# A change to a kernel

A Trainium2 kernel in raw Bass. Each change is traced through the code before it is run; then its result is given, and at the end why.

## The inputs

From the reference program:

~~~python
D_MODEL = 2048
BATCH = 1
SEQ = 256
DEPTH = 2
N_MIXERS = 2
N_GLA_LAYERS = (DEPTH + 1) // 2
N_FOX_LAYERS = DEPTH // 2
GLA_HEADS = 4
GLA_KEY_DIM = D_MODEL // 2
GLA_VAL_DIM = D_MODEL
GLA_HEAD_K = GLA_KEY_DIM // GLA_HEADS
GLA_HEAD_V = GLA_VAL_DIM // GLA_HEADS
GLA_GATE_RANK = 16
GLA_GATE_TEMP = 16.0
GLA_CHUNK = 64
GLA_IN = 2 * GLA_KEY_DIM + 2 * GLA_VAL_DIM + GLA_GATE_RANK
FOX_HEAD_DIM = 128
FOX_HEADS = D_MODEL // FOX_HEAD_DIM
FOX_BLOCK = 128
FOX_IN = 4 * D_MODEL + FOX_HEADS
D_FF = ((8 * D_MODEL + 2) // 3 + 255) // 256 * 256
RMS_EPS = 1e-6
kernel_name = "hybrid_gla_fox_interleaved"
_drawn_inputs = setup_inputs
def setup_inputs(seed: int = 0) -> dict:
    key = jax.random.key(seed)
    ks = jax.random.split(key, 17)
    f32 = jnp.float32
    def nrm(k, shape, scale):
        return jax.random.normal(k, shape, f32) * scale
    D = D_MODEL
    return {
        "x": nrm(ks[0], (BATCH, SEQ, D), 1.0),
        "norm_mix": 1.0 + nrm(ks[1], (DEPTH, D), 0.02),
        "norm_ffn": 1.0 + nrm(ks[2], (DEPTH, D), 0.02),
        "gla_w_in": nrm(ks[3], (N_GLA_LAYERS, D, GLA_IN), D ** -0.5),
        "gla_w_g2": nrm(ks[4], (N_GLA_LAYERS, GLA_GATE_RANK, GLA_KEY_DIM), GLA_GATE_RANK ** -0.5),
        "gla_b_g2": nrm(ks[5], (N_GLA_LAYERS, GLA_KEY_DIM), 0.02),
        "gla_o_gain": 1.0 + nrm(ks[6], (N_GLA_LAYERS, GLA_HEAD_V), 0.02),
        "gla_w_o": nrm(ks[7], (N_GLA_LAYERS, GLA_VAL_DIM, D), GLA_VAL_DIM ** -0.5),
        "fox_w_in": nrm(ks[8], (N_FOX_LAYERS, D, FOX_IN), D ** -0.5),
        "fox_b_f": 1.0 + nrm(ks[9], (N_FOX_LAYERS, FOX_HEADS), 0.1),
        "fox_q_gain": 1.0 + nrm(ks[10], (N_FOX_LAYERS, FOX_HEAD_DIM), 0.02),
        "fox_k_gain": 1.0 + nrm(ks[11], (N_FOX_LAYERS, FOX_HEAD_DIM), 0.02),
        "fox_w_o": nrm(ks[12], (N_FOX_LAYERS, D, D), D ** -0.5),
        "ffn_w_gate": nrm(ks[13], (DEPTH, D, D_FF), D ** -0.5),
        "ffn_w_up": nrm(ks[14], (DEPTH, D, D_FF), D ** -0.5),
        "ffn_w_down": nrm(ks[15], (DEPTH, D_FF, D), D_FF ** -0.5),
    }
def setup_inputs(seed=0):
    import zlib
    import numpy as np
    out = dict(_drawn_inputs(seed))
    spreads = {}
    factors = {'norm_ffn': 3.019,
     'gla_b_g2': 8.0,
     'gla_o_gain': 4.389,
     'fox_b_f': 36.2,
     'fox_q_gain': 32.992,
     'fox_k_gain': 34.592}
    for name, (base, spread) in spreads.items():
        noise = np.random.default_rng([zlib.crc32(name.encode()), seed]).standard_normal(out[name].shape)
        drawn = base * np.exp(spread * noise) if base else spread * noise
        out[name] = __import__('jax').numpy.asarray(drawn.astype(out[name].dtype))
    for name, factor in factors.items():
        out[name] = (out[name] * factor).astype(out[name].dtype)
    return out
~~~

## The kernel

This version passes the check below. Parts that the changes do not touch are left out, as marked.

~~~python
from contextlib import ExitStack
import numpy as np
import concourse.bass as bass
from concourse import mybir
F32 = mybir.dt.float32
F32R = mybir.dt.float32r
U32 = mybir.dt.uint32
ALU = mybir.AluOpType
ACT = mybir.ActivationFunctionType
AX = mybir.AxisListType
P = 128
Q = 32
SLOTS = 4
KC_CHUNK = 2
N = 512
TB = 2
# ... lines 17 to 19 left out
class Lin:
# ... lines 21 to 30 left out
    def v(self):
        return self.base if self.reg is None else self.reg * self.per + self.base
# ... lines 33 to 39 stand in the diff
    CH = KC // KC_CHUNK
    DFF = w_gate.shape[2]
# ... lines 42 to 49 stand in the diff
    FPH = GF // GH
    HD = P
    FH = D // HD
    QT = KD // N
    assert S == TB * P and HV == N and HD == P and R == FH == 16
    C = {}
    c = 0
    for name, chunks in (("gla_in", (2 * QT + 2 * DT) * CH), ("gla_o", DT * CH), ("ffn0", 2 * FT * CH),
                         ("down0", DT * HCH), ("fox_in", 4 * DT * CH), ("fox_o", DT * CH),
                         ("ffn1", 2 * FT * CH), ("down1", DT * HCH)):
        C[name] = c
# ... lines 61 to 107 left out
    with ctx:
        def sb(name, shape, dt=F32):
            return ctx.enter_context(nc.sbuf_tensor(name, shape, dt))
        def sem(name):
            return ctx.enter_context(nc.semaphore(name))
# ... lines 113 to 115 left out
        sb("pad", [P, (-(-(-nc.sbuf_base // 32) * 32)) % ALIGN // 4])
# ... lines 117 to 123 left out
        xt_hi = sb("xt_hi", [P, KC, S], F32R)
        xt_lo = sb("xt_lo", [P, KC, S], F32R)
# ... lines 126 to 133 left out
        gcol = sb("gcol", [P, 84])
        b_f = sb("b_f", [FH, 1])
# ... lines 136 to 151 left out
        def at(name, shape, offset, dt=F32):
# ... lines 153 to 155 left out
        K = 1024
# ... lines 157 to 161 left out
        x_raw = at("x_turned_raw", [P, KC, S], 32 * K)
# ... lines 163 to 172 left out
        NW = Q + R
        NCOLS = KC * NW + P - NW
        wn = at("gla_wn", [P, NCOLS], 54 * K)
# ... lines 176 to 179 left out
        w_g2 = at("gla_w_g2", [2 * Q + R, KD], 78 * K)
        w_g2s = at("gla_w_g2_split", [2 * Q + R, KD], 86 * K, F32R)
        nrS = at("gla_narrow_split", [2 * Q + R, S], 90 * K, F32R)
        nrT = at("gla_narrow_T", [R, S], 91 * K)
        narrow_low = at("narrow_low", [R, S], 84 * K)
        ac = at("gla_ac", [P, GH, P], 86 * K)
# ... lines 186 to 191 left out
        fwn = at("fox_wn", [P, NCOLS], 64 * K)
# ... lines 193 to 198 left out
        def over(name, shape, address, dt=F32):
# ... lines 200 to 220 left out
        c_dram = nc.dram_tensor("minus_c", [FH, S], F32, kind="Internal").ap()
        acc = ctx.enter_context(nc.psum_tensor("acc", [P, 2, TB, N], F32))
        tp = ctx.enter_context(nc.psum_tensor("tp", [P, 4, S], F32))
        wk = ctx.enter_context(nc.psum_tensor("wk", [P, 2, N], F32))
        wk4 = wk[:, :, :].rearrange("p b (f t) -> p (b f) t", t=S)
        landed = [sem(f"chunk_landed_{s}") for s in range(SLOTS)]
        hi_done, lo_done, chunk_used = sem("hi_done"), sem("lo_done"), sem("chunk_used")
        x_landed = [sem(f"x_landed_{t}") for t in range(DT)]
        half_landed = [sem(f"x_turned_half_landed_{h}") for h in range(CH)]
        half_hi, half_lo = sem("x_half_hi"), sem("x_half_lo")
        rows_summed, last_stored = sem("last_rows_summed"), sem("last_rows_stored")
        gains_landed, small_landed = sem("gains_landed"), sem("small_landed")
# ... lines 233 to 239 stand in the diff
        gate_done = sem("gate_done")
        out_stored = sem("out_stored")
# ... lines 242 to 248 stand in the diff
        e_done, u_done, l_done, la_done, b_done = (sem("exp_done"), sem("u_done"), sem("ln_done"),
                                                   sem("log_gate_done"), sem("running_sum_done"))
# ... lines 251 to 274 left out
        GAIN_MIX0, GAIN_MIX1, GAIN_FFN0, GAIN_FFN1, GAIN_O, BIAS_G, GAIN_QK = 0, 16, 32, 48, 64, 68, 76
        @block.sync
        def _(sp):
            def load(src, row, col, c, j, kept=0):
                slot = j % SLOTS
                wait(sp, lo_done, c + (j - SLOTS + 1 + kept))
                sp.dma_start(
                    raw[:, slot, :].rearrange("p (k n) -> p k n", n=N),
                    src[row:row + KC_CHUNK * P, bass.ds(col, N) if not isinstance(col, int) else slice(col, col + N)]
                    .rearrange("(k p) n -> p k n", p=P)).then_inc(landed[slot], 16)
# ... lines 285 to 289 left out
            def swiglu(layer, c_up, c_down):
# ... lines 291 to 296 left out
                for i in range(DT // 2):
                    for n, (kind, t, j) in enumerate(ORDER[layer][i]):
                        load(w_down[layer], j * KC_CHUNK * P, i * (2 * N) + t * N, Lin(c_down + 2 * HCH * i), n,
                             int(n >= SLOTS and ORDER[layer][i][n - SLOTS][:2] == ("seven", 0)))
            def load_half(h):
                s = slice(h * KC_CHUNK, (h + 1) * KC_CHUNK)
                sp.dma_start(x_raw[:, s, :], x_turned[:, s, :]).then_inc(half_landed[h], 16)
            def load_x(t):
# ... lines 305 to 311 stand in the diff
                    load_half(h)
                for t in x_before.get(j, ()):
                    load_x(t)
                load(gla_w_in[0], j % CH * KC_CHUNK * P, j // CH * N, Lin(C["gla_in"]), j)
            project(gla_w_in[0], 2 * N, 2 * QT + 2 * DT - 2, C["gla_in"] + 2 * CH)
            project(gla_w_o[0], 0, DT, C["gla_o"])
            swiglu(0, C["ffn0"], C["down0"])
            project(fox_w_in[0], 0, 3 * DT, C["fox_in"])
# ... lines 320 to 327 left out
        def _(pe):
# ... lines 329 to 337 left out
            def tile(pair, c, off, hi, lo, chunks=CH, turn_n=None, mid=None, before=None, ready=None,
                     rows_first=False, second=ident, first=None):
                for j in range(chunks):
# ... lines 341 to 345 left out
                    if j == 4:
                        if turn_n is not None:
                            turn(turn_n, second)
                        if mid is not None:
                            mid()
                    if j == 6 and turn_n is not None:
# ... lines 352 to 359 stand in the diff
                    if rows_first and j == chunks - 1:
                        order = [(r, b) for b in range(TB) for r in range(KC_CHUNK)]
                    for r, b in order:
                        k = j * KC_CHUNK + r
                        wh = w_hi[:, slot, r * N:(r + 1) * N]
                        wl = w_lo[:, slot, r * N:(r + 1) * N]
                        o = acc[:, pair, b, :]
                        xh, xl = hi[:, k, b * P:(b + 1) * P], lo[:, k, b * P:(b + 1) * P]
# ... lines 368 to 372 left out
                    last.then_inc(chunk_used, 1)
# ... lines 374 to 377 left out
            def seven_products(c, n, j, step, first, last, ends, layer):
# ... lines 379 to 383 left out
                pe.wait_ge(lo_done, c + n + 1)
# ... lines 385 to 390 left out
                three(acc[:, 0, 0, :], ht_hi[:, k + 1, block0], ht_lo[:, k + 1, block0], w_hi[:, a, lower],
                      w_lo[:, a, lower], False, ends).then_inc(chunk_used, 1)
                pe.wait_ge(lo_done, c + n + 2)
                three(acc[:, 1, 0, :], s_hi[i][:, jj, 3, :], s_lo[i][:, jj, 3, :], w_hi[:, b, lower],
                      w_lo[:, b, lower], first, False).then_inc(chunk_used, 1)
# ... lines 396 to 405 left out
            def gate_up(layer, c_up, i):
# ... lines 407 to 410 left out
                for n, (kind, t, j) in enumerate(ORDER_GU):
                    a = (c.base + n) % SLOTS
                    if kind == "seven" and t == 0:
# ... lines 414 to 416 left out
                        wait(pe, lo_done, c + (n + 1))
# ... lines 418 to 421 left out
                        three(acc[:, 0, 0, :], xt_hi[:, k + 1, block0], xt_lo[:, k + 1, block0], w_hi[:, a, lower],
                              w_lo[:, a, lower], False, last).then_inc(chunk_used, 1)
                        wait(pe, lo_done, c + (n + 2))
# ... lines 425 to 428 left out
                        three(acc[:, 1, 0, :], s_high[:, 3, :], s_low[:, 3, :], w_hi[:, b, lower],
                              w_lo[:, b, lower], first, False).then_inc(chunk_used, 1)
# ... lines 431 to 437 left out
                    elif kind == "one":
                        wait(pe, lo_done, c + (n + 1))
# ... lines 440 to 446 left out
                        last.then_inc(chunk_used, 1)
            def down(c, layer, ready):
                for pp in range(DT // 2):
                    c0 = c + pp * 2 * HCH
                    for n, (kind, t, j) in enumerate(ORDER[layer][pp]):
# ... lines 452 to 459 left out
                        slot = (c0 + n) % SLOTS
                        pe.wait_ge(lo_done, c0 + n + 1)
# ... lines 462 to 474 left out
                        last.then_inc(chunk_used, 1)
            def narrow_product(hl, which):
                pe.wait_ge(narrow_lo, which + 1)
# ... lines 478 to 482 left out
            def rstd_row(which):
                pe.wait_ge(diag_made, which + 1)
# ... lines 485 to 489 left out
            def out_and_ffn(c_o, g_o, c_up, g_up, c_down, g_down, second):
# ... lines 491 to 501 left out
                down(c_down, int(g_down is None), g_up + FT)
# ... lines 503 to 505 left out
            pe.wait_ge(ident_made, 1)
# ... lines 507 to 528 stand in the diff
                pe.matmul(wk[:, 1, 0:TB], flip[:, :], rstd[:, 0, :], start=True, stop=True).then_inc(rstd_flipped, 1)
            levels = ["diag", "far"] + list(LEVELS)
            def z_product(half):
                pe.wait_ge(nr_split, 3)
                pe.wait_ge(g2_lo, 1)
# ... lines 534 to 578 left out
            jobs[slots[first + 2]] = lambda: (turn(Lin(gy), flip), o_product(2))
            jobs[slots[first + 3]] = lambda: (turn(Lin(gy + 1), flip), o_product(3))
# ... lines 581 to 587 stand in the diff
                if (t, 2) in jobs:
                    jobs[t, 2]()
            out_and_ffn(C["gla_o"], G["gla_o"], C["ffn0"], G["ffn0"], C["down0"], G["down0"], flip)
            tile(0, Lin(C["fox_in"]), 0, xt_hi, xt_lo, turn_n=Lin(G["down0"] + DT - 1))
            tile(1, Lin(C["fox_in"]), CH, xt_hi, xt_lo)
            narrow_product(fwn_hl, 1)
            tile(0, Lin(C["fox_in"]), 2 * CH, xt_hi, xt_lo, mid=lambda: rstd_row(1))
            tile(1, Lin(C["fox_in"]), 3 * CH, xt_hi, xt_lo)
            with pe.Fori(2, DT) as i:
                for t in range(2):
                    tile(t, Lin(C["fox_in"], 2 * CH, i), t * CH, xt_hi, xt_lo)
# ... lines 599 to 621 left out
            def pv(g):
                pe.wait_ge(pT_done, 4 * g + 4)
                pe.wait_ge(fv_done, DT)
                if g == 0:
                    pe.wait_ge(max_done, FH)
# ... lines 627 to 643 left out
            jobs[slots[first + 9]] = lambda: (pe.wait_ge(pT_done, FH), turn(Lin(fy)), pv(1))
# ... lines 645 to 652 left out
        def _(ac):
# ... lines 654 to 658 left out
            def hi(c, j):
                slot = (c.base + j) % SLOTS
                cj = c + j
                wait(ac, landed[slot], cj.rounds() * 16 + 16)
                wait(ac, chunk_used, cj + (1 - SLOTS))
                nc.scalar.activation(w_hi[:, slot, :], raw[:, slot, :], ACT.Copy).then_inc(hi_done, 1)
# ... lines 665 to 701 left out
            def down(c, layer, events):
                for pp in range(DT // 2):
                    c0 = c + pp * 2 * HCH
                    for n, (kind, t, j) in enumerate(ORDER[layer][pp]):
                        if (kind, t) == ("seven", 1):
                            slot = (c0 + n) % SLOTS
                            ac.wait_ge(landed[slot], (c0 + n) // SLOTS * 16 + 16)
                            ac.wait_ge(chunk_used, c0 + n + 1 - SLOTS)
                            nc.scalar.activation(w_hi[:, slot, N:2 * N], raw[:, slot, N:2 * N],
                                                 ACT.Copy).then_inc(hi_done, 1)
# ... lines 712 to 716 left out
            def gate_up(layer, c_up, i, silu, turn):
                c = gate_chunk(c_up, i)
                for n, (kind, t, j) in enumerate(ORDER_GU):
                    if (kind, t) == ("seven", 1):
                        slot = (c.base + n) % SLOTS
                        wait(ac, landed[slot], (c + n).rounds() * 16 + 16)
                        wait(ac, chunk_used, c + (n + 1 - SLOTS))
                        nc.scalar.activation(w_hi[:, slot, N:2 * N], raw[:, slot, N:2 * N],
                                             ACT.Copy).then_inc(hi_done, 1)
# ... lines 726 to 743 left out
            def squares(n, norm, t):
                src = stage[:, :, :] if n is not None else xres[:, :, t * N:(t + 1) * N]
# ... lines 746 to 762 left out
            def turn_h(layer, n, t):
                wait(ac, moved, (t + (layer * FT + 1)) * 256)
                dst = ht_hi[:, bass.ds(t.v * 4, 4), :] if t.reg is not None else ht_hi[:, 4 * t.base:4 * t.base + 4, :]
# ... lines 766 to 776 left out
            def scaled(dst, pair, used, scale, func, done, free=None):
                wait(ac, chunk_used, used)
# ... lines 779 to 784 left out
            def narrow_split(src, hl, which):
                ac.wait_ge(narrow_landed[which], 16)
                nc.scalar.activation(hl[:, :], src[:, :], ACT.Copy).then_inc(narrow_hi, 1)
            def narrow_read(which):
                ac.wait_ge(narrow_mm, which + 1)
                nc.scalar.activation(narrow[:, :], wk[0:R, 0, 0:S], ACT.Copy)
                nc.scalar.activation(narrow_low[:, :], wk[Q:Q + R, 0, 0:S], ACT.Copy).then_inc(narrow_out, 1)
            def out_and_ffn(c_o, g_o, c_up, g_up, c_down, g_down, norm, first, first_turn, after):
# ... lines 793 to 798 left out
                def silu(i):
                    count = i if isinstance(i, int) else 0
                    reg = i is not None and not isinstance(i, int)
                    wait(ac, chunk_used, Lin(c_up + CH, 2 * CH, i) if reg else Lin(c_up + (2 * count + 1) * CH))
# ... lines 803 to 830 left out
                if not layer:
                    gain = GAIN_MIX1
                    done = DONE[layer]
                    for t, pp, n in ((0, 0, done[0] + 6), (1, 1, 6), (2, 1, done[1] + 6)):
# ... lines 835 to 855 stand in the diff
                    k = KC_CHUNK * h + kk
                    last = nc.scalar.activation(xt_hi[:, k, :], x_raw[:, k, :], ACT.Copy,
                                                scale=gcol[:, GAIN_MIX0 + k:GAIN_MIX0 + k + 1])
                last.then_inc(half_hi, 1)
            ac.wait_ge(gains_landed, 16)
            c0 = Lin(C["gla_in"])
# ... lines 862 to 870 left out
            def stage_qk(t):
                ac.wait_ge(chunk_used, C["gla_in"] + (t + 1) * CH)
                if t:
                    ac.wait_ge(qk_turned, t)
                for b in range(TB):
                    scale = (qrstd if t < QT else grstd)[:, b:b + 1]
# ... lines 877 to 883 stand in the diff
                for f in range(4):
                    ff = 4 * half + f
                    last = nc.scalar.activation(absz[:, ff, :], wk4[:, f, :], ACT.Abs,
                                                bias=gcol[:, BIAS_G + ff:BIAS_G + ff + 1])
# ... lines 888 to 934 left out
                if (t, 2) in jobs:
                    jobs[t, 2]()
# ... lines 937 to 945 stand in the diff
                            squares(None, 0, tt)
                else:
                    tile(c0, t * CH, lambda: empty(t - 1), None, jobs.get((t, 1)))
            out_and_ffn(C["gla_o"], G["gla_o"], C["ffn0"], G["ffn0"], C["down0"], G["down0"], 1,
                        lambda: empty(2 * QT + 2 * DT - 1), lambda: turn_y(gy + 3, 3, GAIN_O), 2)
            cf = C["fox_in"]
            def raw_squares(t):
                wait(ac, chunk_used, Lin(cf + (t.base + 1) * CH, t.per * CH, t.reg))
# ... lines 954 to 970 left out
            def scale_k(t):
                ac.wait_ge(fqk_turned, t + 1)
                if t == DT:
                    link(nc.scalar.activation(gqk[:, :], gcol[:, GAIN_QK:GAIN_QK + 1], ACT.Copy,
                                              scale=gcol[:, GAIN_QK + DT:GAIN_QK + DT + 1]))
                s = fqk[:, 4 * t:4 * t + 4, :]
                nc.scalar.activation(s, s, ACT.Copy, scale=gqk[:, 0:1]).then_inc(k_scaled, 1)
            tile(Lin(cf), 0, lambda: squares(G["down0"] + 3, 2, 3),
                 lambda: turn_x(G["down0"] + 3, GAIN_MIX1, 3))
# ... lines 980 to 986 stand in the diff
                link(nc.scalar.activation(fz[:, 1, :], fz[:, 0, :], ACT.Abs))
                link(nc.scalar.activation(fz[:, 2, :], fz[:, 1, :], ACT.Exp, scale=-1.0))
# ... lines 989 to 1007 left out
            def prob_read(h0):
                for h in (h0, h0 + 1):
                    ac.wait_ge(prob_turned, h + 1)
                    src = tp[:, 2 * (h % 2):2 * (h % 2) + 2, :].rearrange("p a t -> p (a t)")
                    nc.scalar.activation(pT[:, h, :], src[:, 0:3 * P], ACT.Copy).then_inc(pT_done, 1)
# ... lines 1013 to 1037 left out
        def _(ve):
# ... lines 1039 to 1043 left out
            def lo(c, j):
                slot = (c.base + j) % SLOTS
                wait(ve, hi_done, c + (j + 1))
                nc.vector.tensor_tensor(w_lo[:, slot, :], raw[:, slot, :], w_hi[:, slot, :].bitcast(F32),
                                        ALU.subtract).then_inc(lo_done, 1)
# ... lines 1049 to 1072 left out
            def add_x(n, m, pair, used, t, saved):
                ve.wait_ge(chunk_used, used)
# ... lines 1075 to 1090 left out
            def swap_h(n, first, count):
# ... lines 1092 to 1095 left out
                src = stage[:, :, :].rearrange("p b (k c) -> p b k c", c=P)
                dst = hraw[:, :, :].rearrange("p k (b t) -> p b k t", t=P)
# ... lines 1098 to 1102 left out
            def squares_h(n):
                wait(ve, staged, n + 1)
                dst = ht_sq.rearrange("p j (k b c) -> p b k j c", b=TB, c=Q)
# ... lines 1106 to 1114 left out
            def sums(layer, i):
                src = hraw[:, :, :].rearrange("p i (j r b c) -> p r b j i c", r=KC_CHUNK, b=TB, c=Q)
                a11, a12, a21, a22 = (src[:, r, b] for b in range(TB) for r in range(KC_CHUNK))
                dst = s_raw[i][:, :, :, :].rearrange("p j d (i c) -> p d j i c", c=Q)
# ... lines 1119 to 1123 left out
                nc.vector.tensor_tensor(dst[:, 3], a12, dst[:, 1], ALU.subtract).then_inc(sum_raw, 1)
            def later_sums(layer, i, c_down):
                s = slice(4 * i, 4 * i + 4)
                ve.wait_ge(chunk_used, c_down)
# ... lines 1128 to 1131 left out
                src = h_pair.rearrange("p (j r) (b t) -> p j r b t", r=KC_CHUNK, t=P)
                a11, a12, a21, a22 = (src[:, :, r, b, :] for b in range(TB) for r in range(KC_CHUNK))
                dst = s_raw[i]
# ... lines 1135 to 1137 left out
                nc.vector.tensor_tensor(dst[:, :, 3, :], a12, dst[:, :, 1, :], ALU.subtract).then_inc(sum_raw, 1)
# ... lines 1139 to 1143 left out
            def x_sums(layer):
                for h, raw_ in enumerate(xs_raw):
# ... lines 1146 to 1149 left out
                    src = hraw[:, 0:size, :].rearrange("p (j r) (b t) -> p j r b t", r=KC_CHUNK, t=P)
# ... lines 1151 to 1165 left out
            def gate_up(layer, c_up, i, hidden, turn, swap):
# ... lines 1167 to 1169 left out
                for n, (kind, t, j) in enumerate(ORDER_GU):
# ... lines 1171 to 1189 left out
                    if (kind, t) == ("seven", 1):
                        wait(ve, hi_done, c + (n + 1))
                        nc.vector.tensor_tensor(w_lo[:, a, N:2 * N], raw[:, a, N:2 * N],
                                                w_hi[:, a, N:2 * N].bitcast(F32), ALU.subtract).then_inc(lo_done, 1)
# ... lines 1194 to 1206 left out
                    if n == 15:
# ... lines 1208 to 1215 left out
                        wait(ve, chunk_used, c + GATE_ENDS)
# ... lines 1217 to 1255 left out
            def down(c, layer, events):
                for pp in range(DT // 2):
                    c0 = c + pp * 2 * HCH
                    for n, (kind, t, j) in enumerate(ORDER[layer][pp]):
# ... lines 1260 to 1263 left out
                        elif (kind, t) == ("seven", 1):
                            slot = (c0 + n) % SLOTS
                            ve.wait_ge(hi_done, c0 + n + 1)
                            nc.vector.tensor_tensor(w_lo[:, slot, N:2 * N], raw[:, slot, N:2 * N],
                                                    w_hi[:, slot, N:2 * N].bitcast(F32),
                                                    ALU.subtract).then_inc(lo_done, 1)
# ... lines 1270 to 1291 left out
            def narrow_split(src, hl, which):
                ve.wait_ge(narrow_hi, which + 1)
# ... lines 1294 to 1296 left out
            def sum_narrow(which):
                ve.wait_ge(narrow_out, which + 1)
                nc.vector.tensor_tensor(narrow[:, :], narrow[:, :], narrow_low[:, :],
                                        ALU.add).then_inc(narrow_sum, 1)
                ve.wait_ge(narrow_sum, which + 1)
            def out_and_ffn(c_o, g_o, c_up, g_up, c_down, g_down, m, norm, first, first_turn, saved):
# ... lines 1303 to 1311 left out
                def hidden(i):
                    wait(ve, chunk_used, Lin(c_up + (i.base + 1) * 2 * CH, i.per * 2 * CH, i.reg))
# ... lines 1314 to 1332 left out
                def hidden_joined(i):
                    end = gate_chunk(c_up, i)
                    wait(ve, chunk_used, end)
# ... lines 1336 to 1379 left out
                    swapped(g_down + t, pp, (5, 6, 7, 8) if t % 2 else range(n + 1, n + 5))
                    events[spot(pp, n + 9)] = lambda t=t: turn_x(g_down + t, GAIN_MIX1, t, hraw)
# ... lines 1382 to 1387 stand in the diff
                    k = KC_CHUNK * h + kk
                    last = nc.vector.scalar_tensor_tensor(
                        out=xt_lo[:, k, :], in0=x_raw[:, k, :],
                        scalar=gcol[:, GAIN_MIX0 + k:GAIN_MIX0 + k + 1], in1=xt_hi[:, k, :].bitcast(F32),
                        op0=ALU.mult, op1=ALU.subtract)
                last.then_inc(half_lo, 1)
            def swap_qk(t, first, count):
# ... lines 1395 to 1397 left out
                src = stage[:, :, :].rearrange("p b (k c) -> p b k c", c=P)
                dst = (qT if t < QT else kT)[:, f:f + 4, :].rearrange("p k (b t) -> p b k t", t=P)
# ... lines 1400 to 1406 left out
            def rstd_diagonal(norm):
# ... lines 1408 to 1411 left out
                for b in range(TB):
                    scale = grstd[:, b:b + 1] if norm == 0 else rstd[:, norm, b:b + 1]
                    last = nc.vector.tensor_scalar(diag[:, b, :], ident[:, :], scale, None, ALU.mult)
                last.then_inc(diag_made, 1)
            def narrow_T_read():
                sum_narrow(0)
# ... lines 1418 to 1424 stand in the diff
                nc.vector.tensor_tensor(nrS[2 * Q:2 * Q + R, :], nrT[:, :], nrS[0:R, :].bitcast(F32),
                                        ALU.subtract).then_inc(nr_split, 1)
                ve.wait_ge(g2_hi, 1)
                s = slice(Q, Q + R)
                nc.vector.tensor_tensor(w_g2s[s, :], w_g2[s, :], w_g2s[s, :].bitcast(F32), ALU.subtract).then_inc(g2_lo, 1)
# ... lines 1430 to 1481 left out
            def keep(m):
# ... lines 1483 to 1486 left out
                if m:
                    src = wk[:, 0, :].rearrange("p (h t) -> p h t", h=GH)
# ... lines 1489 to 1497 left out
                for b in range(TB):
                    dst = a0[:, :, 0:P] if b == 0 else a1[:, :, :]
# ... lines 1500 to 1528 left out
            def after(t):
                if (t, 2) in jobs:
# ... lines 1531 to 1536 stand in the diff
                    narrow_split(wn, wn_hl, 0)
# ... lines 1538 to 1540 left out
            out_and_ffn(C["gla_o"], G["gla_o"], C["ffn0"], G["ffn0"], C["down0"], G["down0"], 4, 1,
                        lambda: after(2 * QT + 2 * DT - 1), lambda: turn_y(gy + 3, 3, GAIN_O), 0)
            cf = C["fox_in"]
            def swap_heads(t, first):
                if first == 0:
                    ve.wait_ge(fqk_staged, t + 1)
                src = stage[:, :, :].rearrange("p b (k c) -> p b k c", c=P)
                dst = fqk[:, 4 * t:4 * t + 4, :].rearrange("p k (b t) -> p b k t", t=P)
# ... lines 1549 to 1562 left out
            def fz_read():
# ... lines 1564 to 1566 left out
                nc.vector.tensor_scalar(fz[:, 0, :], fz[:, 1, :], b_f[:, 0:1], None, ALU.add).then_inc(narrow_T, 1)
# ... lines 1568 to 1598 left out
            def reciprocals():
                ve.wait_ge(prob_done, FH)
# ... lines 1601 to 1631 left out
            def last_x(t, used):
                ve.wait_ge(chunk_used, used)
# ... lines 1634 to 1642 left out
            for b in range(TB):
# ... lines 1644 to 1646 left out
                else:
                    ve.wait_ge(chunk_used, C["down1"] + DT * HCH)
# ... lines 1649 to 1651 left out
        def _(po):
            chain = [0]
            def link(ins):
                ins.then_inc(pool_chain, 1)
                chain[0] += 1
                po.wait_ge(pool_chain, chain[0])
            def rsqrt(out_, v, size, tmp, done):
# ... lines 1659 to 1664 left out
                nc.gpsimd.tensor_tensor(out_, y, t, ALU.mult).then_inc(done, 1)
            def x_rstd(norm):
                po.wait_ge(squared, DT * (norm + 1))
# ... lines 1668 to 1671 left out
            def move(layer, t):
                n = G[f"ffn{layer}"] + t
                po.wait_ge(turned, n + 1)
                po.wait_ge(tp_hi, n)
                po.wait_ge(tp_lo, n)
                if t == 0:
                    po.wait_ge(x_sum_raw, layer + 1)
                elif t <= EARLY:
                    po.wait_ge(sum_raw, layer * SETS[0] + t)
                for i in range(4):
                    for j in range(4):
                        po.dma_start(hraw[Q * j:Q * j + Q, i, :], ht_sq[Q * i:Q * i + Q, j, :]).then_inc(moved, 16)
            def save(n, t):
                po.wait_ge(staged, n + 1)
                nc.gpsimd.tensor_copy(xres[:, :, t * N:(t + 1) * N], stage[:, :, :]).then_inc(x_saved, 1)
            link(nc.gpsimd.memset(ident[:, :], 0.0))
            nc.gpsimd.affine_select(out=ident[:, :], in_=ident[:, :], compare_op=ALU.not_equal, fill=1.0, base=0,
                                    pattern=[[-1, P]], channel_multiplier=1).then_inc(ident_made, 1)
# ... lines 1690 to 1698 stand in the diff
            for m, w in enumerate(LEVELS[:-1]):
                v = masks[:, m, :].rearrange("p (g w) -> p g w", w=w)
# ... lines 1701 to 1712 left out
            po.wait_ge(b_done, 1)
            nc.gpsimd.tensor_tensor(dec[:, :, 0:P], bT[:, :, P - 1:P].to_broadcast([P, GF, P]), bT[:, :, 0:P],
                                    ALU.subtract).then_inc(d_done, 1)
            for m, h in enumerate(LEVELS):
                po.wait_ge(fac_done, m + 1)
# ... lines 1718 to 1725 left out
            for h in range(GH):
                po.wait_ge(o_out, h + 1)
# ... lines 1728 to 1730 left out
            x_rstd(1)
            for t in range(FT):
# ... lines 1733 to 1740 stand in the diff
                                    pattern=[[-1, P]], channel_multiplier=1).then_inc(neg_made, 1)
            def head_scales(t):
                po.wait_ge(head_sum, t + 1)
                rsqrt(hrstd[:, :], hsum[:, :], HD, [psc[:, k, :] for k in range(3)], pool_chain)
                chain[0] += 1
                po.wait_ge(pool_chain, chain[0])
                nc.gpsimd.tensor_tensor(hscale[:, :].rearrange("p (b h) -> p b h", h=4),
                                        hrstd[:, :].rearrange("p (b h) -> p b h", h=4),
                                        rstd[:, 2, :].unsqueeze(2).to_broadcast([P, TB, 4]),
                                        ALU.mult).then_inc(head_rstd, 1)
# ... lines 1751 to 1756 left out
            po.wait_ge(narrow_T, 2)
            po.wait_ge(l_done, 2)
# ... lines 1759 to 1763 left out
            po.wait_ge(c_ready, 1)
            po.dma_start(c_dram, fz[:, 1, :]).then_inc(c_stored, 16)
            for g in range(DT):
                head_scales(4 + g)
                if g == 0:
                    po.wait_ge(c_stored, 16)
                spread_bias(g)
            po.wait_ge(bias_landed, 16 * DT)
            last_half = bias[:, :, P:S]
            nc.gpsimd.affine_select(out=last_half, in_=last_half, compare_op=ALU.is_ge, fill=NEG, base=0,
                                    pattern=[[0, FH], [-1, P]], channel_multiplier=1).then_inc(bias_ready, 1)
# ... lines 1775 to 1779 left out
            for t in range(DT - 1):
                po.wait_ge(staged, G["ffn1"] + FT + t + 1)
# ... lines 1782 to 1789 stand in the diff
    from concourse import mybir as _mybir
    from concourse.bass_utils import run_bass_kernel_spmd as _run
# ... lines 1792 to 1794 left out
    laid = dict(inputs)
    x = _np.asarray(inputs["x"])[0]
    turned = _np.concatenate([x[:P], x[P:][::-1]]).T
    laid["x_turned"] = turned.reshape(-1, P, x.shape[0]).transpose(1, 0, 2)
# ... lines 1799 to 1804 stand in the diff
        args.append(nc.dram_tensor(f"in_{name}_dram", a.shape, _mybir.dt.from_np(a.dtype), kind="ExternalInput").ap())
    args.append(nc.dram_tensor("out_0_dram", inputs["x"].shape, _mybir.dt.float32, kind="ExternalOutput").ap())
    build(nc, *args)
    r = _run(nc, [arrays], core_ids=[0])
    return r.results[0]["out_0_dram"]
~~~

## The check

Each version is built for the chip and then run in the instruction-level simulator with its race detector on. The run must end, and the outputs must be finite and agree with the reference within bounds. A version can fail by a data race, a semaphore race, a deadlock, NaN or inf, wrong values, a read of memory that it has not written, or a refusal by the build. The simulator fills memory that was never written with NaN and refuses most reads of bytes that still belong to an earlier tile.

## Change 1, to the kernel above

~~~diff
--- before.py
+++ after.py
@@ -33,7 +33,8 @@
 def wait(eng, sem, count):
     if count.reg is not None or count.base > 0:
         eng.wait_ge(sem, count.v)
-def build(nc, x, x_turned, gains, gla_w_in, gla_w_g2, gla_w_o, fox_w_in, fox_b_f, fox_w_o, w_gate, w_up, w_down, out):
+def build(nc, x, x_turned, gains, gla_narrow, fox_narrow, gla_w_g2, fox_b_f, gla_w_in, gla_w_o, fox_w_in, fox_w_o, w_gate, w_up,
+          w_down, out):
     S, D = x.shape[1], x.shape[2]
     KC = D // P
     DT = D // N
@@ -42,8 +43,8 @@
     FT = DFF // N
     HC = DFF // P
     HCH = HC // KC_CHUNK
-    R = gla_w_g2.shape[1]
-    KD = gla_w_g2.shape[2]
+    R = P // 8
+    KD = gla_w_g2.shape[1]
     GF = KD // P
     HV = N
     GH = D // HV
@@ -233,7 +234,6 @@
         narrow_landed = [sem("gla_narrow_landed"), sem("fox_narrow_landed")]
         flip_made, rstd_flipped, grstd_ready = sem("flip_made"), sem("rstd_flipped"), sem("gla_rstd_ready")
         ident_made, masks_made, consts_made = sem("ident_made"), sem("masks_made"), sem("consts_made")
-        pad_made = sem("narrow_pad_made")
         staged, turned, tp_hi, tp_lo = sem("staged"), sem("turned"), sem("tp_hi_read"), sem("tp_lo_read")
         squared, x_saved, rstd_ready = sem("squared"), sem("x_saved"), sem("rstd_ready")
         pool_chain, dve_chain, act_chain = sem("pool_chain"), sem("dve_chain"), sem("act_chain")
@@ -242,7 +242,7 @@
         narrow_hi, narrow_lo, narrow_mm, narrow_out = (sem("narrow_hi"), sem("narrow_lo"), sem("narrow_mm"),
                                                        sem("narrow_out"))
         narrow_sum, nr_split = sem("narrow_summed"), sem("narrow_T_split")
-        g2_zero, g2_hi, g2_lo = sem("w_g2_pad_made"), sem("w_g2_high"), sem("w_g2_low")
+        split_zero, g2_hi, g2_lo = sem("narrow_split_zeroed"), sem("w_g2_high"), sem("w_g2_low")
         row_done, narrow_T = sem("rstd_row_done"), sem("narrow_T_ready")
         diag_made = sem("rstd_diagonal_made")
         z_mm, z_abs, z_min = sem("z_product"), sem("z_abs"), sem("z_min")
@@ -305,7 +305,7 @@
                 s = slice(t * N, (t + 1) * N)
                 sp.dma_start(xres[:, :, s], x[0, :, s].rearrange("(b p) n -> p b n", p=P)) \
                     .then_inc(x_landed[t], 16)
-            half_before = {0: (0,), 1: (1,), 2: (2,), 3: (3,), 4: (4,), 5: (5,6,7)}
+            half_before = {1: (1,), 2: (2,), 3: (3,), 4: (4,), 5: (5, 6, 7)}
             x_before = {5: (0,), 6: (1,), 7: (2,), 8: (3,)}
             for j in range(2 * CH):
                 for h in half_before.get(j, ()):
@@ -352,8 +352,8 @@
                         wait(pe, tp_hi, turn_n + 1)
                         wait(pe, tp_lo, turn_n + 1)
                     slot = (c.base + off + j) % SLOTS
-                    if first is not None and j == 0:
-                        first(slot)
+                    if first is not None and j < 2:
+                        first(j, slot)
                         continue
                     wait(pe, lo_done, c + (off + j + 1))
                     order = [(r, b) for r in range(KC_CHUNK) for b in range(TB)]
@@ -507,22 +507,24 @@
             warm_up(20)
             pe.wait_ge(flip_made, 1)
             def first_halves(j):
-                if j:
+                if j > 1:
                     pe.wait_ge(half_hi, j + 1)
                     pe.wait_ge(half_lo, j + 1)
-            def first_chunk(slot):
+            def first_chunks(j, slot):
                 blocks = [(r, b) for r in range(KC_CHUNK) for b in range(TB)]
                 wh, wl = ([w[:, slot, r * N:(r + 1) * N] for r in range(KC_CHUNK)] for w in (w_hi, w_lo))
-                pe.wait_ge(half_hi, 1)
-                pe.wait_ge(hi_done, C["gla_in"] + 1)
+                xh, xl = ([[t[:, KC_CHUNK * j + r, b * P:(b + 1) * P] for b in range(TB)] for r in range(KC_CHUNK)]
+                          for t in (xt_hi, xt_lo))
+                pe.wait_ge(half_hi, j + 1)
+                pe.wait_ge(hi_done, C["gla_in"] + j + 1)
                 for r, b in blocks:
-                    pe.matmul(acc[:, 0, b, :], xt_hi[:, r, b * P:(b + 1) * P], wh[r], start=(r == 0), stop=False)
-                pe.wait_ge(half_lo, 1)
+                    pe.matmul(acc[:, 0, b, :], xh[r][b], wh[r], start=(j == 0 and r == 0), stop=False)
+                pe.wait_ge(half_lo, j + 1)
                 for r, b in blocks:
-                    pe.matmul(acc[:, 0, b, :], xt_lo[:, r, b * P:(b + 1) * P], wh[r], start=False, stop=False)
-                pe.wait_ge(lo_done, C["gla_in"] + 1)
+                    pe.matmul(acc[:, 0, b, :], xl[r][b], wh[r], start=False, stop=False)
+                pe.wait_ge(lo_done, C["gla_in"] + j + 1)
                 for r, b in blocks:
-                    last = pe.matmul(acc[:, 0, b, :], xt_hi[:, r, b * P:(b + 1) * P], wl[r], start=False, stop=False)
+                    last = pe.matmul(acc[:, 0, b, :], xh[r][b], wl[r], start=False, stop=False)
                 last.then_inc(chunk_used, 1)
             def flip_rstd():
                 pe.wait_ge(rstd_ready, 1)
@@ -581,7 +583,7 @@
             jobs[slots[first + 4]] = lambda: turn(Lin(gy + 2), flip)
             for t in range(2 * QT + 2 * DT):
                 tile(t % 2, Lin(C["gla_in"]), t * CH, xt_hi, xt_lo, mid=jobs.get((t, 1)),
-                     before=first_halves if t == 0 else None, first=first_chunk if t == 0 else None)
+                     before=first_halves if t == 0 else None, first=first_chunks if t == 0 else None)
                 if t == 0:
                     narrow_product(wn_hl, 0)
                     flip_rstd()
@@ -835,21 +837,17 @@
                         events[spot(pp, n)] = lambda t=t: squares(g_down + t, after, t)
                         events[spot(pp, n + 6)] = lambda t=t: turn_x(g_down + t, GAIN_MIX1, t, hraw)
                 down(c_down, layer, events)
-            def load_narrow(dst, src, which):
-                ac.wait_ge(pad_made, 1 + which)
-                ac.dma_start(dst[:, 0:KC * NW].rearrange("p (k r) -> p k r", r=NW)[:, :, 0:R],
-                             src.rearrange("(k p) r -> p k r", p=P)).then_inc(narrow_landed[which], 16)
+            def load_half(h):
+                s = slice(h * KC_CHUNK, (h + 1) * KC_CHUNK)
+                ac.dma_start(x_raw[:, s, :], x_turned[:, s, :]).then_inc(half_landed[h], 16)
             ac.dma_start(gcol[:, :], gains).then_inc(gains_landed, 16)
+            load_half(0)
             ac.wait_ge(consts_made, 1)
             link(nc.scalar.activation(act[:, 0, 0:2], nhalf[:, 0:2], ACT.Copy))
-            def small_loads(j):
-                if j == 2:
-                    load_narrow(wn, gla_w_in[0][:, 2 * KD + 2 * D:2 * KD + 2 * D + R], 0)
-                elif j == 3:
-                    ac.wait_ge(g2_zero, 1)
-                    for q in range(3):
-                        ac.dma_start(w_g2[q * Q:q * Q + R, :], gla_w_g2[0]).then_inc(small_landed, 16)
-                    ac.dma_start(b_f[:, :], fox_b_f.rearrange("a h -> h a")).then_inc(small_landed, 16)
+            def small_loads():
+                ac.dma_start(wn[:, :], gla_narrow).then_inc(narrow_landed[0], 16)
+                ac.dma_start(w_g2[:, :], gla_w_g2).then_inc(small_landed, 16)
+                ac.dma_start(b_f[:, :], fox_b_f).then_inc(small_landed, 16)
             def half_x(h):
                 ac.wait_ge(half_landed[h], 16)
                 for kk in range(KC_CHUNK):
@@ -877,7 +875,7 @@
                     last = nc.scalar.activation(stage[:, b, :], acc[:, t % 2, b, :], ACT.Copy, scale=scale)
                 last.then_inc(qk_staged, 1)
             def gate_weights():
-                ac.wait_ge(small_landed, 64)
+                ac.wait_ge(small_landed, 32)
                 nc.scalar.activation(w_g2s[:, :], w_g2[:, :], ACT.Copy).then_inc(g2_hi, 1)
             def z_read(half):
                 ac.wait_ge(z_mm, half + 1)
@@ -937,9 +935,11 @@
             for t in range(2 * QT + 2 * DT):
                 if t == 0:
                     for j in range(CH):
-                        half_x(j)
+                        if j:
+                            half_x(j)
                         hi(c0, j)
-                        small_loads(j)
+                        if j == 2:
+                            small_loads()
                         if j == CH - 1:
                             narrow_split(wn, wn_hl, 0)
                         for tt in {6: (0,), 7: (1, 2, 3)}.get(j, ()):
@@ -980,7 +980,7 @@
             ac.wait_ge(rstd_ready, 3)
             ac.wait_ge(x_saved, 2 * DT)
             ac.wait_ge(chunk_used, C["fox_in"])
-            load_narrow(fwn, fox_w_in[0][:, 3 * D:3 * D + FH], 1)
+            ac.dma_start(fwn[:, :], fox_narrow).then_inc(narrow_landed[1], 16)
             ac.wait_ge(turned, G["down0"] + DT)
             def forget():
                 ac.wait_ge(narrow_T, 2)
@@ -1382,6 +1382,12 @@
                 down(c_down, layer, events)
             ve.wait_ge(gains_landed, 16)
             c0 = Lin(C["gla_in"])
+            def first_high():
+                ve.wait_ge(half_landed[0], 16)
+                for k in range(KC_CHUNK):
+                    last = nc.vector.tensor_scalar(xt_hi[:, k, :], x_raw[:, k, :],
+                                                   gcol[:, GAIN_MIX0 + k:GAIN_MIX0 + k + 1], None, ALU.mult)
+                last.then_inc(half_hi, 1)
             def half_x(h):
                 ve.wait_ge(half_hi, h + 1)
                 for kk in range(KC_CHUNK):
@@ -1418,7 +1424,7 @@
                 ve.wait_ge(row_done, 1)
                 nc.vector.tensor_tensor(nrT[:, :], narrow[:, :], wk[0:R, 1, 0:S], ALU.mult).then_inc(narrow_T, 1)
                 ve.wait_ge(narrow_T, 1)
-                ve.wait_ge(g2_zero, 2)
+                ve.wait_ge(split_zero, 1)
                 for q in range(2):
                     nc.vector.tensor_copy(nrS[q * Q:q * Q + R, :], nrT[:, :]).then_inc(nr_split, 1)
                 ve.wait_ge(nr_split, 2)
@@ -1531,6 +1537,7 @@
                     jobs[t, 2]()
             for t in range(2 * QT + 2 * DT):
                 if t == 0:
+                    first_high()
                     for j in range(CH):
                         half_x(j)
                         lo(c0, j)
@@ -1690,9 +1697,7 @@
             link(nc.gpsimd.memset(flip[:, :], 0.0))
             nc.gpsimd.affine_select(out=flip[:, :], in_=flip[:, :], compare_op=ALU.not_equal, fill=1.0, base=1 - P,
                                     pattern=[[1, P]], channel_multiplier=1).then_inc(flip_made, 1)
-            nc.gpsimd.memset(wn[:, :], 0.0).then_inc(pad_made, 1)
-            nc.gpsimd.memset(w_g2[:, :], 0.0).then_inc(g2_zero, 1)
-            nc.gpsimd.memset(nrS[:, :].bitcast(F32), 0.0).then_inc(g2_zero, 1)
+            nc.gpsimd.memset(nrS[:, :].bitcast(F32), 0.0).then_inc(split_zero, 1)
             link(nc.gpsimd.memset(nhalf[:, :], -0.5))
             nc.gpsimd.memset(ones[:, :], 1.0).then_inc(consts_made, 1)
             x_rstd(0)
@@ -1733,8 +1738,6 @@
                 move(0, t)
             for t in range(DT):
                 save(G["down0"] + t, t)
-            po.wait_ge(chunk_used, C["fox_in"])
-            nc.gpsimd.memset(fwn[:, :], 0.0).then_inc(pad_made, 1)
             x_rstd(2)
             link(nc.gpsimd.memset(masks[:, 0, :], 0.0))
             nc.gpsimd.affine_select(out=masks[:, 0, :], in_=masks[:, 0, :], compare_op=ALU.is_ge, fill=NEG, base=0,
@@ -1782,8 +1785,8 @@
                 po.dma_start(out[0, :, t * N:(t + 1) * N].rearrange("(b p) n -> p b n", p=P), stage[:, :, :]) \
                     .then_inc(out_stored, 16)
             po.wait_ge(out_stored, 16 * (DT - 1))
-_INS = ['x', 'x_turned', 'gains', 'gla_w_in', 'gla_w_g2', 'gla_w_o', 'fox_w_in', 'fox_b_f', 'fox_w_o', 'ffn_w_gate',
-        'ffn_w_up', 'ffn_w_down']
+_INS = ['x', 'x_turned', 'gains', 'gla_narrow', 'fox_narrow', 'gla_w_g2', 'fox_b_f', 'gla_w_in', 'gla_w_o', 'fox_w_in',
+        'fox_w_o', 'ffn_w_gate', 'ffn_w_up', 'ffn_w_down']
 def kernel(**inputs):
     import numpy as _np
     import concourse.bacc as _bacc
@@ -1799,6 +1802,16 @@
     rows = [_np.asarray(inputs[n]).reshape(-1, P) for n in ("norm_mix", "norm_ffn", "gla_o_gain", "gla_b_g2")]
     rows += [_np.asarray(inputs[n]).reshape(1, P) for n in ("fox_q_gain",) * 4 + ("fox_k_gain",) * 4]
     laid["gains"] = _np.concatenate(rows).T
+    d, r = x.shape[1], P // 8
+    kd = _np.asarray(inputs["gla_w_g2"]).shape[2]
+    def padded(w):
+        w = _np.pad(w.reshape(-1, P, r), ((0, 0), (0, 0), (0, Q)))
+        return _np.pad(w.transpose(1, 0, 2).reshape(P, -1), ((0, 0), (0, P - Q - r)))
+    laid["gla_narrow"] = padded(_np.asarray(inputs["gla_w_in"])[0][:, 2 * kd + 2 * d:2 * kd + 2 * d + r])
+    laid["fox_narrow"] = padded(_np.asarray(inputs["fox_w_in"])[0][:, 3 * d:3 * d + r])
+    laid["gla_w_g2"] = _np.pad(_np.stack([_np.asarray(inputs["gla_w_g2"])[0]] * 3),
+                               ((0, 0), (0, Q - r), (0, 0))).reshape(3 * Q, kd)[:2 * Q + r]
+    laid["fox_b_f"] = _np.asarray(inputs["fox_b_f"]).reshape(r, 1)
     for name in _INS:
         a = _np.ascontiguousarray(laid[name])
         arrays[f"in_{name}_dram"] = a
~~~

### Trace

1. The diff in order.
   - `build` takes `gla_narrow` and `fox_narrow`; `R = P // 8`; `KD` comes from `gla_w_g2.shape[1]`.
   - Semaphore `pad_made` goes; `g2_zero` becomes `split_zero`.
   - Sync no longer loads x half 0.
   - PE: `first(j, slot)` covers chunks 0 and 1 through `first_chunks`, which writes `acc[:, 0, b, :]`.
   - ACT: `load_half(0)` is new; `small_loads` moves whole padded arrays into `wn`, `w_g2`, `b_f`; `gate_weights` waits for 32; `half_x(0)` is skipped; `fwn` is loaded by a plain DMA.
   - VE: `first_high` writes `xt_hi` columns k = 0, 1 and increments `half_hi`; `narrow_T_read` waits `split_zero` 1.
   - Pool: memsets of `wn`, `w_g2`, `fwn` go.
   - Host: `_INS`, the padded arrays and the reshaped `fox_b_f`.

2. Host shapes. `NW` = 32 + 16 = 48 and `NCOLS` = 16·48 + 128 − 48 = 848. `padded` takes a [2048, 16] slice, reshapes to (16, 128, 16), pads the last axis to 48, transposes to [128, 768] and pads by 128 − 32 − 16 = 80, giving [128, 848]. That equals `wn` and `fwn`, and element (p, 48k + r) is w[128k + p, r], the place where the removed `load_narrow` put it. For `w_g2`, three [16, 1024] copies padded to 32 rows make [96, 1024], cut to 2·32 + 16 = 80 rows, equal to `[2 * Q + R, KD]`. `fox_b_f` is [16, 1], as `b_f`. The order in `_INS` matches the signature name by name, with `out` appended last. This closes.

3. Zero padding and its waits. Every byte that the memsets zeroed in `wn`, `w_g2` and `fwn` now arrives by DMA. `w_g2` and `b_f` give 16 each on `small_landed`, 32 in all, so the wait for 32 requires both in full. `nrS` is still zeroed by Pool, and its only increment of `split_zero` makes 1, as the wait asks. No printed use of `pad_made` or `g2_zero` remains. Closed.

4. Addresses of the early loads. `x_raw` is 32K to 48K, `wn` 54K to about 57.3K, `w_g2` 78K to 82K, `narrow_low` from 84K: the printed ranges do not meet. `fwn` is loaded after `ac.wait_ge(chunk_used, C["fox_in"])`, the wait the removed Pool memset had, and also after `rstd_ready` 3 and `x_saved` 2·DT on ACT. The other overlays in that region are in left-out lines; the printed waits are no weaker than the old pair.

5. The x halves. Half 0 comes from ACT's queue, `half_landed[0]`; halves 1 to 7 from Sync, each with its own semaphore: `{1: (1,), 2: (2,), 3: (3,), 4: (4,), 5: (5, 6, 7)}`. Every half is loaded once. ACT issues half 0 before its wait on `consts_made`, so no cycle arises there. VE waits `gains_landed` 16 before `first_high`, so `gcol` is present.

6. PE trips. For j = 0, `slot` = 0; `start` is true only for r = 0, in each of the two banks b, and each bank has one group. For j = 1, slot 1, k = 2 and 3, `start` false: it accumulates. Each call increments `chunk_used` once, so chunk counts hold. From j = 2 `first_halves` waits `half_hi` j + 1. `xh[r][b]` selects `[128, 128]` from row `KC_CHUNK * j + r`; `xh, xl` unpack a generator of two, which is legal. The arithmetic closes.

7. The new instruction `first_high`: `nc.vector.tensor_scalar(xt_hi..., x_raw..., gcol[...], None, ALU.mult)`. Both operands are in SBUF, the scalar is a [P, 1] fp32 pointer, the Trainium skill's page on VectorE allows it, and `xt_lo` is computed by subtracting whatever `xt_hi` holds. Value and legality close.

8. Who increments `half_hi` now? VE once, by `first_high`, for half 0; ACT seven times, by `half_x(1)` to `half_x(7)`. Before the change ACT gave all eight, so count h + 1 meant halves 0 to h in queue order. The question: is ACT's first increment ordered after VE's?
   - ACT's path for t = 0: j = 0 skips `half_x`, then `hi(c0, 0)` waits `landed[0]` 16 and a `chunk_used` count of 0 + 1 − 4, which `wait` skips. Then j = 1: `half_x(1)` does `ac.wait_ge(half_landed[1], 16)` and two activations, the last with `.then_inc(half_hi, 1)`.
   - `half_landed[1]` is a Sync DMA issued before weight chunk 1; load 0 and load 1 need `lo_done` counts of at most −2, so they do not wait. Nothing in this chain depends on VE.
   - VE's path: `gains_landed`, `half_landed[0]`, two `tensor_scalar`. Nothing in it waits on ACT's activations either.
   The two increments are therefore unordered. The Trainium skill's architecture overview says each engine has its own instruction stream and that engines synchronize only through semaphores.

9. Which waits does that reach?
   - PE in `first_chunks(0, 0)`: `pe.wait_ge(half_hi, j + 1)`, that is 1, then `pe.wait_ge(hi_done, C["gla_in"] + j + 1)`, an ACT increment that precedes `half_x(1)`. Count 1 can be met by ACT's increment for half 1 while `xt_hi[:, 0:2, :]` is still being written by VE. The matmuls would then read it unordered.
   - VE in `half_x(0)`: `ve.wait_ge(half_hi, h + 1)`, again 1, meant to cover its own write. ACT's increment can meet that too, and the skill's VectorE page warns that without a semaphore the same-engine read-after-write is not safe.
   - Wait for 2 is safe: after VE's one increment the second can only be ACT's half 1, or, if VE is late, ACT's halves 1 and 2 make 2 with half 0 still missing. So that count is ambiguous as well. This corrects the first clause of this line: 2 is not safe either.
   Can early arrival of half 0 rescue it? It makes VE first in one timing, but DMA completion across queues is not ordered, so it is no ordering.

10. Remaining places. `half_lo` is incremented by VE only. `rstd_row`, `z_read` and the fox part keep their semaphores, each with one incrementing engine in the printed lines. No deadlock: every count is still reached, since 1 + 7 = 8.

11. Weighing. Layout, loads, counts and PE accumulation close. The one fault is `half_hi`, now raised by two engines with no order between VE's `first_high` and ACT's `half_x(1)`, while PE and VE wait for count 1. That ambiguity exists on every schedule and is the form a semaphore check names; the unordered read of `xt_hi` is its consequence. The forecast is a semaphore race, first at the wait on `half_hi` for 1.

Verdict before the run: it fails with a semaphore race (chance of passing: 6 in 100).

### Result

The version failed with a semaphore race.

~~~text
SemaphoreRace: DVE (I-12465) waits for semaphore $119 x_half_hi >= 1, which can be met by Activation (I-9710) (incremented it to 1) and also by DVE (I-12463) (incremented it to 2): on hardware the wait may pass after either.
~~~

## Trying a fix

Steps 8 and 9 found it: I-12465 is `half_x(0)`'s wait on `half_hi` for 1, I-9710 `half_x(1)`'s increment to 1, I-12463 `first_high`'s to 2. ACT must wait for `first_high` before `half_x(1)`; that mends PE's waits too and leaves every count as it is.

~~~diff
--- before.py
+++ after.py
@@ -936,4 +936,6 @@
                 if t == 0:
                     for j in range(CH):
+                        if j == 1:
+                            ac.wait_ge(half_hi, 1)
                         if j:
                             half_x(j)
~~~

The first increment of `half_hi` can now only be VE's, and ACT's seven follow it, so each count h + 1 again covers halves 0 to h on PE and VE. A deadlock is unlikely: `first_high` needs only `gains_landed` and `half_landed[0]`, whose DMAs ACT issues earlier. The remaining risk is a fault that the race hid, likely in an overlay whose users stand in left-out lines, now that Pool's memsets are gone. Chance of passing: 86 in 100.

The patched version passed the check.

The pass confirms that ordering ACT's `half_x(1)` after `first_high` removes the race, and no left-out overlay fault showed; the patched version was not run on a chip. The patch cures the fault but adds more order than the data needs: half 1 does not depend on half 0, so the overlap of `half_x(1)` with `first_high` is given up. VE still makes half 0, beside `hi(c0, 0)`.

## Why change 1 failed

Where equal increments come from two engines and the waiter knows neither, as here, one that a wait did not count is safe only if ordered after the wait or after the increments it counted; the message applies that rule. Before the change ACT's queue alone ordered all eight. A chip can be harmed: PE could read `xt_hi[:, 0:2, :]` before VE writes it. VE's reads each have one VE instruction in between, which the Trainium skill's VectorE page measured as removing the stale read.

The trace in hindsight. Step 8 decided it, and step 9 rightly named the waits for 1. Step 9's withdrawal of its clause on count 2 was false for PE. PE reaches its wait for 2 only after `half_lo` 1, which VE raises after `first_high`, so VE's increment is already in and the second is ACT's half 1. VE's own wait for 2 stands behind `first_high` in its queue, which alone proves no order, since the reported wait for 1 stands there too; but any two increments include ACT's half 1, and that is the half that VE's `half_x(1)` reads. The warning of a stale read by VE overlooked the VE instruction between each write and its read. Step 10's count holds: 1 + 7 = 8.

Step 4 rested partly on overlays in left-out lines. The patched version keeps the same loads and `tensor_scalar` and passed, which settles steps 2, 4, 6 and 7 for the check, not for the chip.

To carry over. When one trip of a counted producer loop moves to another engine, check whether its increment still goes to the shared semaphore; if the two engines are not ordered there, either restore an order in which each increment that a wait did not count comes after that wait or after the increments it counted, as the patch did by putting the remaining trips after the moved one, or give the moved trip its own semaphore and recount the waits that remain.
